# A change to a kernel

A Trainium2 kernel in Tile for eight cores. Each change is traced through the code before it is run; then its result is given, and at the end why.

## The inputs

From the reference program:

~~~python
D_MODEL = 1024
BATCH = 1
SEQ = 2048
DEPTH = 1
MLSTM_HEADS = 4
MLSTM_HEAD_DIM = 128
MLSTM_WIDTH = MLSTM_HEADS * MLSTM_HEAD_DIM
MLSTM_CHUNK = 128
N_GATES = 4 * MLSTM_HEADS
MLA_HEADS = 4
QK_NOPE = 128
QK_ROPE = 64
V_HEAD = 128
Q_LORA = 256
KV_LORA = 128
MLA_WIDTH = MLA_HEADS * V_HEAD
Q_BLOCK = 128
ROPE_THETA = 10000.0
D_MIX = MLSTM_WIDTH + MLA_WIDTH
OFF_Q = 0
OFF_K = OFF_Q + MLSTM_WIDTH
OFF_V = OFF_K + MLSTM_WIDTH
OFF_O = OFF_V + MLSTM_WIDTH
OFF_G = OFF_O + MLSTM_WIDTH
OFF_CQ = OFF_G + N_GATES
OFF_CKV = OFF_CQ + Q_LORA
OFF_KR = OFF_CKV + KV_LORA
IN_COLS = OFF_KR + QK_ROPE
D_FF = 2816
CONV_WIDTH = 3
PLE_DIM = 256
EPS = 1e-6
kernel_name = 'hybrid_mlstm_mla_convffn_block'
~~~

The reference program's inputs, by name, type and shape, before any split over the cores:

~~~text
x: bfloat16 [1, 2048, 1024]
p: bfloat16 [1, 1, 2048, 256]
ln_mix_g: bfloat16 [1, 1024]
w_in: bfloat16 [1, 1024, 2512]
b_gates: bfloat16 [1, 16]
conv_qk_w: bfloat16 [1, 3, 1024]
conv_qk_b: bfloat16 [1, 1024]
mlstm_norm_g: bfloat16 [1, 512]
q_norm_g: bfloat16 [1, 256]
w_uq: bfloat16 [1, 256, 768]
kv_norm_g: bfloat16 [1, 128]
w_ukv: bfloat16 [1, 128, 1024]
w_out: bfloat16 [1, 1024, 1024]
ln_ffn_g: bfloat16 [1, 1024]
w_up: bfloat16 [1, 1024, 5632]
conv_ffn_w: bfloat16 [1, 3, 5632]
conv_ffn_b: bfloat16 [1, 5632]
w_down: bfloat16 [1, 2816, 1024]
ple_norm_g: bfloat16 [1, 1024]
w_ple_gate: bfloat16 [1, 1024, 1024]
w_ple_proj: bfloat16 [1, 256, 1024]
ple_post_g: bfloat16 [1, 1024]
final_g: bfloat16 [1024]
~~~

## The kernel

This version passes the check below. Parts that the changes do not touch are left out, as marked.

~~~python
import numpy as np
import concourse.bass as bass
import concourse.tile as tile
from concourse import mybir
from concourse.libnrt import get_dma_mask_from_physical, logical_to_physical_core_id
from concourse.replica_groups import PhysicalAddress
F32 = mybir.dt.float32
F16 = mybir.dt.float16
BF = mybir.dt.bfloat16
AF = mybir.ActivationFunctionType
OP = mybir.AluOpType
AX = mybir.AxisListType
GROUPS = [list(range(8))]
EPS = 1e-6
NEG = -1e30
NCOL = 163
KS = 128 ** -0.5
SC = 192 ** -0.5
def input_shard_spec():
    return {"p": (None, None, ("core_a", "core_b", "hbm"), None)}
def _row(hd):
    return (hd % 2) * 32 + hd // 2
def _percore_table():
    t = np.zeros((8, 128, NCOL), np.float32)
    inv = (np.float32(10000.0) ** (-np.arange(0, 64, 2, dtype=np.float32) / np.float32(64))).astype(np.float32)
    for r in range(8):
# ... lines 27 to 32 left out
        t[r, _row(r), 136] = 1.0
        for hd in range(8):
            t[r, _row(hd), 137 + hd] = 1.0
        t[r, :, 145] = float(r > 0)
        t[r, :, 146] = float(r < 7)
        t[r, :, 147:155] = (j == r - 1)
        t[r, :, 155:163] = (j == r + 1)
    return t
def kernel(tc, ins, outs):
    nc = tc.nc
    out = outs[0]
    V, S, G, T, D = nc.vector, nc.scalar, nc.gpsimd, nc.tensor, nc.sync
    vpid = V.partition_id()
    ptab = nc.inline_tensor(_percore_table(), name="ptab")
    dneg = nc.dram_tensor("dneg", [8, 256], F32)
    dw2 = nc.dram_tensor("dw2", [8, 256], F16)
# ... lines 49 to 52 left out
    with (
        tc.sbuf_pool(name="keep", bufs=1) as K,
        tc.sbuf_pool(name="reg", bufs=1) as R,
        tc.sbuf_pool(name="wk", bufs=2) as W,
        tc.psum_pool(name="ps", bufs=1) as PS,
    ):
        BUFS = {"S": 4, "T": 2, "g": 2}
        def ps(tag, dt=F32, n=512):
            return PS.tile([128, n], dt, name="ps" + tag, tag=tag, bufs=BUFS[tag])
        def psT(dt=F16):
            return ps("T", dt, 1024)
        def bc_load(src, n, name, dt=BF, tag=None):
            t = K.tile([128, n], dt, name=name, tag=tag or name)
            D.dma_start(out=t[:], in_=src.partition_broadcast(128))
            return t
        xt = K.tile([128, 2, 1024], BF, name="xt")
        xh = K.tile([2, 1024], BF, name="xh")
        g_mix = bc_load(ins["ln_mix_g"][0], 1024, "g_mix", tag="gA")
        pid = D.partition_id()
        for b in range(2):
            D.dma_start(out=xt[:, b, :], in_=x[bass.ds(pid * 256 + b * 128, 128), :])
        w464 = R.tile([128, 8, 464], BF, name="w464", offset=32 * 1024)
        for i in range(2):
            D.dma_start(out=w464[:, i * 4:i * 4 + 4, :], in_=w_in[:, i * 4:i * 4 + 4, 2048:2512])
        D.dma_start(out=xh[0:1, :], in_=x[bass.ds((pid * 256 + 2047) % 2048, 1), :])
        D.dma_start(out=xh[1:2, :], in_=x[bass.ds((pid * 256 + 256) % 2048, 1), :])
        tab = K.tile([128, NCOL], F32, name="tab")
        D.dma_start(out=tab[:], in_=ptab[bass.ds(pid, 1), :, :].rearrange("o p c -> (o p) c"))
        bg = bc_load(ins["b_gates"][0], 16, "bg")
        qg = bc_load(ins["q_norm_g"][0], 256, "qg")
        parA_r = K.tile([33, 128], BF, name="parA_r")
        D.dma_start(out=parA_r[0:24, :], in_=ins["conv_qk_w"][0].rearrange("t (m p) -> (t m) p", p=128))
        D.dma_start(out=parA_r[24:32, :], in_=ins["conv_qk_b"][0].rearrange("(m p) -> m p", p=128))
        D.dma_start(out=parA_r[32:33, :], in_=ins["kv_norm_g"][:, :])
        wqk = R.tile([128, 8, 1024], BF, name="wqk", offset=0)
        for i in range(4):
            D.dma_start(out=wqk[:, :, i * 256:(i + 1) * 256], in_=w_in[:, :, i * 256:(i + 1) * 256])
        wukv = K.tile([128, 1024], BF, name="wukv")
        D.dma_start(out=wukv[:], in_=ins["w_ukv"][0])
        wuq = K.tile([128, 2, 768], BF, name="wuq")
        D.dma_start(out=wuq[:], in_=ins["w_uq"][0].rearrange("(k p) n -> p k n", p=128))
        mg = bc_load(ins["mlstm_norm_g"][0], 512, "mg")
        wo = R.tile([128, 8, 512], BF, name="wo", offset=16 * 1024)
        wv = R.tile([128, 8, 512], BF, name="wv", offset=24 * 1024)
        parB_r = K.tile([128, 128], BF, name="parB_r")
        parC_r = K.tile([48, 128], BF, name="parC_r")
        cfw = ins["conv_ffn_w"][0].rearrange("t (m p) -> (t m) p", p=128)
        D.dma_start(out=parB_r[:], in_=cfw[0:128, :])
        D.dma_start(out=parC_r[0:4, :], in_=cfw[128:132, :])
        D.dma_start(out=parC_r[4:48, :], in_=ins["conv_ffn_b"][0].rearrange("(m p) -> m p", p=128))
        wout = [K.tile([128, 4, 1024], BF, name=f"wout{i}", tag=f"wout{i}") for i in range(2)]
        wple = K.tile([128, 2, 1024], BF, name="wple")
        UOFF = [16, 24, 0, 8, 32]
        ups = {}
        def load_up(c):
            t = R.tile([128, 8, 512], BF, name=f"up{c}", offset=UOFF[c % 5] * 1024)
            D.dma_start(out=t[:, :, 0:256], in_=w_up[:, :, c * 256:(c + 1) * 256])
            D.dma_start(out=t[:, :, 256:512], in_=w_up[:, :, 2816 + c * 256:2816 + (c + 1) * 256])
            ups[c] = t
        id32t = K.tile([128, 128], F32, name="id32t")
        V.memset(id32t[:], 1.0)
        G.affine_select(id32t[:], id32t[:], pattern=[[1, 128]], compare_op=OP.is_equal, fill=0.0, base=0, channel_multiplier=-1)
        id32 = id32t[:]
        id16 = K.tile([128, 128], F16, name="id16")
        idb = K.tile([128, 128], BF, name="idb")
        V.tensor_copy(id16[:], id32)
        V.tensor_copy(idb[:], id32)
        phalf = K.tile([128, 1], F32, name="phalf")
        V.memset(phalf[:], -0.5)
        ones32 = K.tile([128, 256], F32, name="ones32")
        V.memset(ones32[:], 1.0)
        def rstd_of(ss, n, scale, name, eps=EPS):
            r = W.tile([128, n], F32, name=name)
            m = W.tile([128, n], F32, name=name + "m")
            V.tensor_scalar(m[:], ss, scale, eps, OP.mult, OP.add)
            G.tensor_tensor(r[:], m[:], phalf[:].to_broadcast([128, n]) if n > 1 else phalf[:], OP.pow)
            return r
        def sumsq(dst, src, n):
            j = W.tile([128, 512], BF, name="junk", tag="junk", bufs=1)
            S.activation(j[:src.shape[0], 0:n], src, AF.Square, accum_out=dst)
        zw = K.tile([128, 256], BF, name="zw")
        V.memset(zw[:], 0.0)
        def warm(ap, n=1):
            for _ in range(n):
                for i in range(0, ap.shape[1], 256):
                    n_ = min(256, ap.shape[1] - i)
                    T.matmul(ap[:, i:i + n_], zw[:, 0:128], zw[:, 0:n_], start=True, stop=True)
        warm(ps("S")[:], 15)
        dum = K.tile([128, 1], F32, name="dum")
        S.activation(dum[:], phalf[:], AF.Square)
        def norm_only(src, rs, gb, xn=None):
            if xn is None:
                xn = W.tile([128, 1024], F16, name="xn", tag="xn")
            for c in range(2):
                cs = slice(c * 512, c * 512 + 512)
                V.scalar_tensor_tensor(xn[:, cs], src[:, cs], rs, gb[:, cs], OP.mult, OP.mult)
            return xn
        def do_T(xn, xT, b):
            for c in range(2):
                tp = psT()
                for k in range(4):
                    kk = c * 4 + k
                    T.transpose(tp[:, k * 128:(k + 1) * 128], xn[:, kk * 128:(kk + 1) * 128], id16[:])
                V.tensor_copy(xT[:, c * 4:c * 4 + 4, 1 + 128 * b:129 + 128 * b], tp[:, 0:512].rearrange("p (k t) -> p k t", k=4))
        xT = K.tile([128, 8, 258], F16, name="xT")
        ssx = K.tile([128, 3], F32, name="ssx")
        V.memset(ssx[:], 1.0)
        for b in range(2):
            xnt = W.tile([128, 1024], F16, name="xn", tag="xn")
            S.activation(xnt[:].bitcast(BF), xt[:, b, :], AF.Square, accum_out=ssx[:, b:b + 1])
            rsx = rstd_of(ssx[:, b:b + 1], 1, 1.0 / 1024, "rsx")
            do_T(norm_only(xt[:, b, :], rsx[:], g_mix[:], xnt), xT, b)
        xhn = W.tile([2, 1024], F16, name="xhn", tag="xn")
        S.activation(xhn[:].bitcast(BF), xh[:], AF.Square, accum_out=ssx[0:2, 2:3])
        rsx = rstd_of(ssx[:, 2:3], 1, 1.0 / 1024, "rsx")
        G.tensor_tensor(xhn[:], xh[:], g_mix[0:2, :], OP.mult)
        G.tensor_scalar(xhn[:], xhn[:], rsx[0:2, :], None, OP.mult)
        mineA = K.tile([128, 384], F16, name="mineA")
        mine32 = K.tile([128, 131], F32, name="mine32")
        mineB = mine32[:].bitcast(F16)
        V.memset(mineB[:, 0:258], 1.0)
        V.memset(mine32[:, 129:131], 0.0)
        gpad = R.tile([128, 2, 2, 64], F32, name="gpad", offset=42 * 1024)
        V.memset(gpad[:], 0.0)
        krn = K.tile([128, 2, 64], F16, name="krn")
        cqn = K.tile([128, 2, 256], F16, name="cqn")
        cqT = K.tile([128, 2, 256], F16, name="cqT")
        def rope(dst, src, b, nh):
            c = tab[:, b * 32:b * 32 + 32]
            s = tab[:, 64 + b * 32:64 + b * 32 + 32]
            if nh > 1:
                c = c.unsqueeze(1).to_broadcast([128, nh, 32])
                s = s.unsqueeze(1).to_broadcast([128, nh, 32])
                x1, x2, sh = src[:, :, 0:32], src[:, :, 32:64], [128, nh, 32]
                d1, d2 = dst[:, :, 0:32], dst[:, :, 32:64]
            else:
                x1, x2, sh = src[:, 0:32], src[:, 32:64], [128, 32]
                d1, d2 = dst[:, 0:32], dst[:, 32:64]
            t = [W.tile(sh, F32, name=f"rp{i}_{nh}", bufs=1) for i in range(4)]
# ... lines 192 to 197 left out
        ssl = K.tile([128, 2, 2], F32, name="ssl")
        lat = []
        for b in range(2):
            pl = ps("g")
            for k in range(8):
                T.matmul(pl[:, 0:464], xT[:, k, 1 + 128 * b:129 + 128 * b], w464[:, k, :], start=k == 0, stop=k == 7)
            lat.append(pl)
        tp = psT()
        for k in range(8):
            T.transpose(tp[:, k * 2:k * 2 + 2], xhn[:, k * 128:(k + 1) * 128], id16[0:2, 0:2])
        hv = tp[:, 0:16].rearrange("p (k t) -> p k t", t=2)
        V.tensor_scalar(xT[:, :, 0:1], hv[:, :, 0:1], tab[:, 145:146], None, OP.mult)
        V.tensor_scalar(xT[:, :, 257:258], hv[:, :, 1:2], tab[:, 146:147], None, OP.mult)
        rcs = []
        for b in range(2):
# ... lines 213 to 217 left out
            j = W.tile([128, 512], BF, name="junk", tag="junk", bufs=1)
            S.activation(j[:, 0:128], pl[:, 272:400], AF.Square, scale=128 ** -0.5, accum_out=ssl[:, b, 1:2])
            S.activation(j[:, 128:384], pl[:, 16:272], AF.Square, scale=1.0 / 16, accum_out=ssl[:, b, 0:1])
            rcs.append(rstd_of(ssl[:, b, :], 2, 1.0, "rc"))
            rope(krn[:, b, :], pl[:, 400:464], b, 1)
        for b in range(2):
            V.tensor_scalar(mineB[:, 129 * b:128 + 129 * b], lat[b][:, 272:400], rcs[b][:, 1:2], None, OP.mult)
        parA = K.tile([128, 33], F32, name="parA")
# ... lines 226 to 229 left out
        kvgs = K.tile([128, 1], F32, name="kvgs")
        V.tensor_scalar(kvgs[:], kvg, SC, None, OP.mult)
        qT = R.tile([128, 8, 256], F16, name="qT", offset=92 * 1024)
        def qk_mm(m):
            pq = ps("S")
            for k in range(8):
                T.matmul(pq[:, 0:258], wqk[:, k, m * 128:(m + 1) * 128], xT[:, k, :], start=k == 0, stop=k == 7)
            return pq
        def qk_act(m, pq):
            t1 = W.tile([128, 256], F32, name="cv", tag="cv", bufs=4)
            S.activation(t1[:], pq[:, 1:257], AF.Identity, bias=parA[:, 24 + m:25 + m], scale=parA[:, 8 + m:9 + m])
            V.scalar_tensor_tensor(t1[:], pq[:, 0:256], parA[:, m:m + 1], t1[:], OP.mult, OP.add)
            V.scalar_tensor_tensor(t1[:], pq[:, 2:258], parA[:, 16 + m:17 + m], t1[:], OP.mult, OP.add)
            S.activation(qT[:, m, :], t1[:], AF.Silu)
        gr = ps("S")
        for b in range(2):
            for f in range(2):
                T.transpose(gr[0:64, (1 - f) * 256 + b * 128:(1 - f) * 256 + b * 128 + 128], gpad[:, b, f, :], id32)
        fr, ir = gr[0:64, 0:256], gr[0:64, 256:512]
        RW = [64, 256]
        ab = R.tile(RW, F32, name="ab", offset=44 * 1024)
        S.activation(ab[:], fr, AF.Abs)
        S.activation(ab[:], ab[:], AF.Exp, scale=-1.0)
        S.activation(ab[:], ab[:], AF.Ln, bias=1.0)
        pq0 = qk_mm(0)
        tp = psT()
# ... lines 256 to 261 left out
        everyA = R.tile([128, 8, 384], F16, name="everyA", offset=57 * 1024)
        every32 = R.tile([128, 8, 131], F32, name="every32", offset=63 * 1024)
        everyB = every32[:].rearrange("p r f -> p (r f)").bitcast(F16).rearrange("p (r f) -> p r f", r=8)
        D.dma_start(out=wo[:], in_=w_in[:, :, 1536:2048])
        D.dma_start(out=wv[:], in_=w_in[:, :, 1024:1536])
        mg = bc_load(ins["mlstm_norm_g"][0], 512, "mg")
        lf = ab
        V.scalar_tensor_tensor(lf[:], fr, 0.0, ab[:], OP.min, OP.subtract)
        Gr = K.tile(RW, F32, name="Gr")
        V.tensor_tensor_scan(Gr[0:32, :], ones32[0:32, :], lf[0:32, :], 0.0, OP.mult, OP.add)
        V.tensor_tensor_scan(Gr[32:64, ::-1], ones32[32:64, :], lf[32:64, ::-1], 0.0, OP.mult, OP.add)
        RT = K.tile([64, 3, 256], F32, name="RT")
        Ar = RT[:, 0, :]
        V.tensor_tensor(Ar, ir, Gr[:], OP.subtract)
        Ml = K.tile(RW, F32, name="Ml")
        V.tensor_tensor_scan(Ml[0:32, :], Ar[0:32, :], Ar[0:32, :], NEG, OP.max, OP.max)
        V.tensor_tensor_scan(Ml[32:64, ::-1], Ar[32:64, ::-1], Ar[32:64, ::-1], NEG, OP.max, OP.max)
        V.tensor_copy(mine32[0:32, 129:130], Gr[0:32, 255:256])
        V.tensor_copy(mine32[32:64, 129:130], Gr[32:64, 0:1])
        V.tensor_copy(mine32[0:32, 130:131], Ml[0:32, 255:256])
        V.tensor_copy(mine32[32:64, 130:131], Ml[32:64, 0:1])
        with tc.collective(replica_groups=GROUPS, shared_outs=[everyA[:], every32[:]], sems=2) as cc:
            inc = cc.remote_dma_broadcast_einops(everyA[:], mineA[:], remote_sem=cc.sems[0], repeat="R p f -> S p R f")
            cc.wait_inc(cc.sems[0], inc, acquire=[everyA[:]])
            inc = cc.remote_dma_broadcast_einops(every32[:], mine32[:], remote_sem=cc.sems[1], repeat="R p f -> S p R f")
            cc.wait_inc(cc.sems[1], inc, acquire=[every32[:]])
# ... lines 288 to 293 left out
        qab = R.tile([128, 4, 256], F16, name="qab", offset=34 * 1024)
        qrT = R.tile([128, 2, 4, 256], F16, name="qrT", offset=36 * 1024)
        qnp = R.tile([128, 4, 256], F16, name="qnp", offset=32 * 1024)
        wkT = K.tile([128, 4, 128], BF, name="wkT")
# ... lines 298 to 318 left out
        for b in range(2):
# ... lines 320 to 323 left out
            qr = W.tile([128, 4, 2, 64], F16, name="qr")
            qtmp = W.tile([128, 4, 64], F16, name="qtmp", bufs=1)
            prs = W.tile([128, 4, 64], F32, name="prs", bufs=1)
# ... lines 327 to 345 left out
        va = K.tile([128, 2, 4, 129], F16, name="va")
        ogm = K.tile([128, 2, 512], F16, name="ogm")
        G.memset(va[:], 1.0)
        def o_proj(b):
            po = ps("g")
            for k in range(8):
                T.matmul(po[:], xT[:, k, 1 + 128 * b:129 + 128 * b], wo[:, k, :], start=k == 0, stop=k == 7)
            th = W.tile([128, 512], F32, name="th", tag="w512")
            S.activation(th[:], po[:], AF.Tanh, scale=0.5)
            V.scalar_tensor_tensor(ogm[:, b, :], th[:], 1.0, mg[:], OP.add, OP.mult)
        def v_proj(b):
            pv = ps("g")
            for k in range(8):
                T.matmul(pv[:], xT[:, k, 1 + 128 * b:129 + 128 * b], wv[:, k, :], start=k == 0, stop=k == 7)
            V.tensor_copy(va[:, b, :, 0:128], pv[:].rearrange("p (h n) -> p h n", h=4))
# ... lines 361 to 368 left out
        pt_ = K.tile([128, 2, 256], BF, name="pt_")
        D.dma_start(out=pt_[:], in_=ins["p"][0, 0].rearrange("(b p) n -> p b n", p=128))
        D.dma_start(out=wple[:], in_=ins["w_ple_proj"][0].rearrange("(k p) n -> p k n", p=128))
        g_post = bc_load(ins["ple_post_g"][0], 1024, "g_post")
        st = {}
        tokA = K.tile([128, 2, 2, 64], F32, name="tokA")
        def tok_A0():
            nMt = K.tile([64, 1], F32, name="nMt")
            V.tensor_scalar(nMt[:], mine32[0:64, 130:131], -1.0, None, OP.mult)
            S.activation(RT[:, 1, :], Ar, AF.Exp, bias=nMt[:])
        def tok_A():
            tk = ps("g")
            for q in range(2):
                for b in range(2):
                    T.transpose(tk[:, (q * 2 + b) * 64:(q * 2 + b) * 64 + 64], RT[:, q, b * 128:b * 128 + 128], id32[0:64, 0:64])
            V.tensor_copy(tokA[:], tk[:, 0:256].rearrange("p (q b r) -> p q b r", q=2, b=2))
        def gate_scalars():
            tots = every32[0:64, :, 129:131]
            tg = K.tile([64, 8], F32, name="tg")
            V.tensor_copy(tg[:], tots[:, :, 0])
            mgs = K.tile([64, 8], F32, name="mgs")
            V.tensor_tensor(mgs[:], tots[:, :, 1], tg[:], OP.add)
            aft = K.tile([64, 8], F32, name="aft")
            V.tensor_tensor_scan(aft[0:32, :], tg[0:32, :], mgs[0:32, :], 0.0, OP.add, OP.max)
            V.tensor_tensor_scan(aft[32:64, ::-1], tg[32:64, ::-1], mgs[32:64, ::-1], 0.0, OP.add, OP.max)
            bef = K.tile([64, 8], F32, name="bef")
# ... lines 395 to 398 left out
            t8 = K.tile([64, 8], F32, name="t8")
            V.tensor_tensor(t8[:], bef[:], oh, OP.mult)
            mp = K.tile([64, 1], F32, name="mp")
            V.tensor_reduce(mp[:], t8[:], AX.X, OP.add)
            Mx = W.tile(RW, F32, name="Mx", bufs=1)
# ... lines 404 to 408 left out
            w2 = W.tile(RW, F16, name="w2", bufs=1)
            S.activation(w2[:], Mx[:], AF.Exp, bias=mp[:], scale=-1.0)
            D.dma_start(out=dw2[0:4, :], in_=w2[0:4, :])
            D.dma_start(out=dw2[4:8, :], in_=w2[32:36, :])
            sarg = K.tile([64, 2, 8], F32, name="sarg")
            V.tensor_tensor(sarg[:, 0, :], bef[:], tg[:], OP.add)
            V.tensor_tensor(sarg[:, 0, :], sarg[:, 0, :], aft[:], OP.subtract)
            V.tensor_tensor(sarg[:, 1, :], mgs[:], aft[:], OP.subtract)
            S.activation(sarg[:], sarg[:], AF.Exp)
            nMb = R.tile([128, 8, 256], F32, name="nMb", offset=68 * 1024)
            D.dma_start(out=nMb[:], in_=dneg[:, :].partition_broadcast(128))
            w2b = R.tile([128, 8, 256], F16, name="w2b", offset=48 * 1024)
            D.dma_start(out=w2b[:], in_=dw2[:, :].partition_broadcast(128))
            V.tensor_tensor(t8[:], sarg[:, 1, :], oh, OP.mult)
            sn = K.tile([64, 1], F32, name="sn")
            V.tensor_reduce(sn[:], t8[:], AX.X, OP.add)
            r16 = K.tile([64, 16], F32, name="r16")
            V.tensor_scalar(r16[:, 0:8], sarg[:, 0, :], tab[0:64, 136:137], None, OP.mult)
            V.tensor_scalar(r16[:, 8:16], tab[0:64, 137:145], sn[:], None, OP.mult)
            V.tensor_tensor(Mx[:], Gr[:], Mx[:], OP.add)
            V.tensor_scalar(Mx[:], Mx[:], -1.0, 85.0, OP.mult, OP.min)
            S.activation(Mx[:], Mx[:], AF.Exp)
            st.update(nMb=nMb, w2b=w2b, r16=r16, Mx=Mx)
        def gate_bc():
            r16, Mx = st["r16"], st["Mx"]
            pw = ps("g")
            T.matmul(pw[:, 0:16], ones32[0:64, 0:128], r16[:], start=True, stop=True)
            for b in range(2):
                T.transpose(pw[:, 64 + b * 64:128 + b * 64], Mx[:, b * 128:b * 128 + 128], id32[0:64, 0:64])
            wb = K.tile([128, 16], F32, name="wb")
            V.tensor_copy(wb[:], pw[:, 0:16])
            flo = K.tile([128, 2, 4, 2], F32, name="flo")
            for b in range(2):
                V.tensor_copy(flo[:, b], pw[:, 64 + b * 64:128 + b * 64].rearrange("p (d z) -> p z d", d=2)[:, 0:4, :])
            st.update(wb=wb, flo=flo)
        kw = [[None, None], [None, None]]
        def kw_step(b):
            tp = psT()
            for h in range(4):
                T.transpose(tp[:, h * 128:(h + 1) * 128], qT[:, 4 + h, b * 128:(b + 1) * 128], id16[:])
            for d in range(2):
                t = R.tile([128, 4, 128], F16, name=f"kw{b}{d}", offset=(82 + 2 * b + d) * 1024)
                V.scalar_tensor_tensor(
                    t[:], tp[:, 0:512].rearrange("p (h n) -> p h n", h=4), KS,
                    tokA[:, 1, b, d * 32:d * 32 + 4].unsqueeze(2).to_broadcast([128, 4, 128]), OP.mult, OP.mult)
                kw[b][d] = t
        GRP = ((0, 1, 2), (3, 4, 5), (6, 7))
        Cm = R.tile([128, 8, 129], F16, name="Cm", offset=86 * 1024)
        Call = R.tile([128, 8, 129], F16, name="Call", offset=40 * 1024)
        def c_step(gi):
            grp = GRP[gi]
            pc = ps("g")
            for i, hd in enumerate(grp):
                h, d = hd // 2, hd % 2
                for b in range(2):
                    T.matmul(pc[:, i * 129:(i + 1) * 129], kw[b][d][:, h, :], va[:, b, h, :], start=b == 0, stop=b == 1)
            n = len(grp)
            V.tensor_tensor(Cm[:, grp[0]:grp[0] + n, :], pc[:, 0:n * 129].rearrange("p (i n) -> p i n", i=n),
                            st["wb"][:, 8 + grp[0]:8 + grp[0] + n].unsqueeze(2).to_broadcast([128, n, 129]), OP.mult)
        def c_send():
            with tc.collective(replica_groups=GROUPS, shared_outs=[Call[:]], sems=1) as cc:
                (recv,) = cc.sems
                inc = cc.remote_dma_broadcast_einops(Call[:], Cm[:], remote_sem=recv, rearrange="R p S f -> S p R f")
                cc.wait_inc(recv, inc, acquire=[Call[:]])
        Cp = R.tile([128, 8, 129], F16, name="Cp", offset=42 * 1024 + 256)
        C16 = R.tile([128, 8, 129], F16, name="C16", offset=45 * 1024)
        def prefix():
            G.memset(Cp[:], 0.0)
            wb = st["wb"]
            dirn = vpid % 2
            for i in range(7):
                cur = dirn * (7 - 2 * i) + i
                nxt = dirn * (5 - 2 * i) + (i + 1)
                V.scalar_tensor_tensor(
                    Cp[:, bass.ds(nxt, 1), :], Cp[:, bass.ds(cur, 1), :], wb[:, bass.ds(cur, 1)],
                    Call[:, bass.ds(cur, 1), :], OP.mult, OP.add)
            with tc.collective(replica_groups=GROUPS, shared_outs=[C16[:]], sems=1) as cc:
                (recv,) = cc.sems
                inc = cc.remote_dma_broadcast_einops(C16[:], Cp[:], remote_sem=recv, rearrange="R p S f -> S p R f")
                cc.wait_inc(recv, inc, acquire=[C16[:]])
        PTm = R.tile([128, 8, 384], F16, name="PTm", offset=76 * 1024)
        Em = {}
        def e_step(h):
            nMb = st["nMb"]
            for d in range(2):
                hd = 2 * h + d
                Em[hd] = W.tile([128, 384], F16, name="Em", tag="Em", bufs=4)
                for s in range(2):
                    lo, hi = (s * 128, 256) if d == 0 else (0, (s + 1) * 128)
                    n = hi - lo
                    o = (0 if s == 0 else 256) if d == 0 else (0 if s == 0 else 128)
                    mk = W.tile([128, 256], F32, name="mk", tag="mk")
                    if d == 0:
                        G.affine_select(mk[:, 0:n], nMb[:, d * 4 + h, lo:hi], pattern=[[1, n]], compare_op=OP.is_ge,
                                        fill=NEG, base=0, channel_multiplier=-1)
                    else:
                        G.affine_select(mk[:, 0:n], nMb[:, d * 4 + h, lo:hi], pattern=[[-1, n]], compare_op=OP.is_ge,
                                        fill=NEG, base=s * 128, channel_multiplier=1)
                    S.activation(Em[hd][:, o:o + n], mk[:, 0:n], AF.Exp, bias=tokA[:, 0, s, d * 32 + h:d * 32 + h + 1])
        def pt_step(h):
            pk = ps("g")
            for s in range(2):
                T.matmul(pk[:, s * 256:(s + 1) * 256], qT[:, 4 + h, s * 128:(s + 1) * 128], qT[:, h, :], start=True, stop=True)
            f, w = 2 * h, 2 * h + 1
            V.scalar_tensor_tensor(PTm[:, f, 0:256], pk[:, 0:256], KS, Em[f][:, 0:256], OP.mult, OP.mult)
            V.scalar_tensor_tensor(PTm[:, f, 256:384], pk[:, 384:512], KS, Em[f][:, 256:384], OP.mult, OP.mult)
            V.scalar_tensor_tensor(PTm[:, w, 0:128], pk[:, 0:128], KS, Em[w][:, 0:128], OP.mult, OP.mult)
            V.scalar_tensor_tensor(PTm[:, w, 128:384], pk[:, 256:512], KS, Em[w][:, 128:384], OP.mult, OP.mult)
        def qs_step():
            w2b = st["w2b"]
            for d in range(2):
                G.tensor_tensor(w2b[:, d * 4:d * 4 + 4, :], w2b[:, d * 4:d * 4 + 4, :], qT[:, 0:4, :], OP.mult)
        yT = K.tile([128, 8, 256], F16, name="yT")
        Xs = {}
        def out_grp(b, gi):
            ts = slice(b * 128, (b + 1) * 128)
            grp = GRP[gi]
            if gi == 0:
                Xs[b] = R.tile([128, 4, 2, 128], F16, name="X", offset=88 * 1024 + 64 + b * 2048 - b * 64)
            X = Xs[b]
            n = len(grp)
            pa = ps("g")
            for i, hd in enumerate(grp):
                h, d = hd // 2, hd % 2
                o = pa[:, i * 129:(i + 1) * 129]
                if d == 0:
                    terms = [(0, 0)] if b == 0 else [(128, 0), (256, 1)]
                else:
                    terms = [(0, 0), (128, 1)] if b == 0 else [(256, 1)]
                for q, (c0, s) in enumerate(terms):
                    T.matmul(o, PTm[:, hd, c0:c0 + 128], va[:, s, h, :], start=q == 0, stop=False)
                T.matmul(o, st["w2b"][:, d * 4 + h, ts], C16[:, hd, :], start=False, stop=True)
            rec = W.tile([128, 3], F32, name="rec")
            den = pa[:, 0:n * 129].rearrange("p (i n) -> p i n", n=129)[:, :, 128]
            fl = st["flo"][:, b].rearrange("p h d -> p (h d)")[:, grp[0]:grp[0] + n]
            V.tensor_copy(rec[:, 0:n], den)
            V.scalar_tensor_tensor(rec[:, 0:n], rec[:, 0:n], -1.0, rec[:, 0:n], OP.mult, OP.max)
            V.tensor_tensor(rec[:, 0:n], rec[:, 0:n], fl, OP.max)
            V.reciprocal(rec[:, 0:n], rec[:, 0:n])
            for i, hd in enumerate(grp):
                S.mul(X[:, hd // 2, hd % 2, :], pa[:, i * 129:i * 129 + 128], rec[:, i:i + 1])
        def out_fin(b):
            X = Xs[b]
            hh = W.tile([128, 4, 128], F32, name="hh", tag="w512")
            G.tensor_tensor(hh[:], X[:, :, 0, :], X[:, :, 1, :], OP.add)
            s4 = W.tile([128, 4], F32, name="s4")
# ... lines 555 to 557 left out
            ya = W.tile([128, 512], F16, name="ya")
            if b == 0:
                G.tensor_tensor(hh[:], hh[:], r4[:].unsqueeze(2).to_broadcast([128, 4, 128]), OP.mult)
                G.tensor_tensor(ya[:], hh[:].rearrange("p h n -> p (h n)"), ogm[:, b, :], OP.mult)
            else:
                for h in range(4):
                    V.scalar_tensor_tensor(ya[:, h * 128:(h + 1) * 128], hh[:, h, :], r4[:, h:h + 1], ogm[:, b, h * 128:(h + 1) * 128], OP.mult, OP.mult)
            return ya
        def out_T(b, ya):
            tp = psT()
            for h in range(4):
                T.transpose(tp[:, h * 128:(h + 1) * 128], ya[:, h * 128:(h + 1) * 128], id16[:])
            V.tensor_copy(yT[:, 0:4, b * 128:(b + 1) * 128], tp[:, 0:512].rearrange("p (h t) -> p h t", h=4))
        oT = R.tile([128, 4, 256], F16, name="oT", offset=32 * 1024)
        Pq, PTq, ots, nms, al = {}, {}, {}, {}, {}
        def s_half(q, g, mx4):
            h, b = q // 2, q % 2
            qs = slice(b * 128, (b + 1) * 128)
            cs = slice(g * 4, g * 4 + 4)
            banks = []
            for blk in range(2):
                sp = ps("S")
                T.matmul(sp[:], qab[:, h, qs], everyA[:, cs, blk * 128:blk * 128 + 128], start=True, stop=False)
                T.matmul(sp[:], qrT[:, blk, h, qs], everyA[:, cs, 256:384], start=False, stop=True)
                V.tensor_reduce(mx4[:, g * 2 + blk:g * 2 + blk + 1], sp[:], AX.X, OP.max)
                banks.append(sp)
            nm = W.tile([128, 1], F32, name="nm", bufs=6)
            V.tensor_reduce(nm[:], mx4[:, 0:g * 2 + 2], AX.X, OP.max, negate=True)
            nms[q, g] = nm
            if g == 0:
                Pq[q] = R.tile([128, 4, 512], F16, name="Pq", offset=(q % 2) * 4096)
            for blk in range(2):
                S.activation(Pq[q][:, g * 2 + blk, :], banks[blk][:], AF.Exp, bias=nm[:])
            if g == 1:
                al[q] = W.tile([128, 1], F32, name="al", bufs=3)
                S.activation(al[q][:], nms[q, 0][:], AF.Exp, bias=nm[:], scale=-1.0)
        def t_grp(q, g):
            if g == 0:
                PTq[q] = R.tile([128, 2, 8, 128], F16, name="PTq", offset=8192 + (q % 2) * 4096)
            tp = psT()
            for i in range(8):
                T.transpose(tp[:, i * 128:(i + 1) * 128], Pq[q][:, g * 2 + i // 4, (i % 4) * 128:(i % 4) * 128 + 128], id16[:])
            (V.tensor_copy if g == 0 else S.copy)(PTq[q][:, g], tp[:].rearrange("p (i n) -> p i n", i=8))
        def pv(q):
            po = ps("g")
            warm(po[:, 258:512], 3)
            for i in range(16):
                half, blk, j = i // 8, (i // 4) % 2, i % 4
                T.matmul(po[:, half * 129:half * 129 + 129], PTq[q][:, half, blk * 4 + j, :], everyB[:, half * 4 + j, 129 * blk:129 * blk + 129],
                         start=i % 8 == 0, stop=i % 8 == 7)
            po0 = W.tile([128, 129], F32, name="po0", bufs=1)
            S.mul(po0[:], po[:, 0:129], al[q][:])
            V.tensor_tensor(po0[:], po0[:], po[:, 129:258], OP.add)
            rd = W.tile([128, 1], F32, name="rd")
            V.reciprocal(rd[:], po0[:, 128:129])
            ots[q] = W.tile([128, 128], F16, name="ot")
            V.tensor_scalar(ots[q][:], po0[:, 0:128], rd[:], None, OP.mult)
        def o_fin(q):
            h, b = q // 2, q % 2
            tp = psT()
            T.transpose(tp[:, 0:128], ots[q][:], id16[:])
            S.mul(oT[:, h, b * 128:(b + 1) * 128], tp[:, 0:128], kvg)
        def w_uv(h, cols=slice(0, 256)):
            py = ps("g")
            n = cols.stop - cols.start
            T.matmul(py[:, 0:n], wukv[:, h * 256 + 128:h * 256 + 256], oT[:, h, cols], start=True, stop=True)
            S.copy(yT[:, 4 + h, cols], py[:, 0:n])
        parF = K.tile([128, 176], F32, name="parF")
        def par_ffn():
            tp = psT(BF)
            T.transpose(tp[:, 0:128], parB_r[:], idb[:])
            T.transpose(tp[:, 128:176], parC_r[:], idb[0:48, 0:48])
            V.tensor_copy(parF[:], tp[:, 0:176])
        ya_ = {}
        fill = {
            -1: [lambda: v_proj(0), lambda: v_proj(1), tok_A, gate_scalars, lambda: load_up(0), lambda: load_up(1)],
            0: [lambda: kw_step(0), lambda: kw_step(1), gate_bc, lambda: c_step(0)],
            1: [lambda: c_step(1), lambda: c_step(2), c_send, lambda: e_step(0)],
            2: [lambda: e_step(1), lambda: pt_step(0), qs_step],
            3: [prefix, lambda: pt_step(1), lambda: e_step(2)],
            4: [lambda: pt_step(2), lambda: e_step(3), par_ffn],
            5: [lambda: pt_step(3), lambda: [out_grp(0, g) for g in range(3)]],
            6: [lambda: ya_.update({0: out_fin(0)}), lambda: [out_grp(1, g) for g in range(3)]],
            7: [lambda: out_T(0, ya_[0]), lambda: ya_.update({1: out_fin(1)})],
        }
        g_ple = bc_load(ins["ple_norm_g"][0], 1024, "g_ple", tag="gA")
        tok_A0()
        for q in range(-1, 8):
            nq = q + 1
            if nq < 8:
                mx4 = W.tile([128, 4], F32, name="mx4")
            for g in range(2):
                if nq < 8:
                    s_half(nq, g, mx4)
                if q >= 0:
                    t_grp(q, g)
            if q >= 1:
                pv(q - 1)
            if q >= 2:
                o_fin(q - 2)
                if (q - 2) % 2 == 1:
                    w_uv((q - 2) // 2)
            for f in fill.get(q, []):
                f()
        o_fin(6)
        w_uv(3, slice(0, 128))
        pv(7)
        h1 = K.tile([128, 2, 1024], F32, name="h1")
        xT2 = K.tile([128, 8, 258], F16, name="xT2", tag="xT")
        ss2 = K.tile([128, 2, 2], F32, name="ss2")
        xn2 = {}
        def out_mm(pw, b, c, ks, first, last):
            for k in ks:
                T.matmul(pw[:], yT[:, k, b * 128:(b + 1) * 128], wout[k // 4][:, k % 4, c * 512:(c + 1) * 512], start=k == first, stop=k == last)
        def out_ew(b, c, pw):
            cs = slice(c * 512, (c + 1) * 512)
            V.tensor_tensor(h1[:, b, cs], pw[:], xt[:, b, cs], OP.add)
            sumsq(ss2[:, b, c:c + 1], h1[:, b, cs], 512)
        def out_norm(b):
            s1 = W.tile([128, 1], F32, name="s1")
            V.tensor_tensor(s1[:], ss2[:, b, 0:1], ss2[:, b, 1:2], OP.add)
            rs2 = rstd_of(s1[:], 1, 1.0 / 1024, "rs2")
            xn2[b] = norm_only(h1[:, b, :], rs2[:], g_ffn[:])
        pw = [ps("S"), ps("S")]
        for c in range(2):
            out_mm(pw[c], 0, c, [4, 5, 6, 0, 1, 2, 3], 4, 7)
        o_fin(7)
        for c in range(2):
            out_mm(pw[c], 0, c, [7], 4, 7)
            out_ew(0, c, pw[c])
        w_uv(3, slice(128, 256))
        out_norm(0)
        out_T(1, ya_[1])
        for c in range(2):
            pw1 = ps("S")
            out_mm(pw1, 1, c, [4, 5, 6, 7, 0, 1, 2, 3], 4, 3)
            out_ew(1, c, pw1)
        out_norm(1)
        ppn = K.tile([128, 2, 1024], F16, name="ppn")
        pT = K.tile([128, 2, 256], BF, name="pT")
# ... lines 698 to 703 left out
        def ple_mm(b):
            pps[b] = [ps("S"), ps("S")]
            for c in range(2):
                for k in range(2):
                    T.matmul(pps[b][c][:], pT[:, k, b * 128:(b + 1) * 128], wple[:, k, c * 512:(c + 1) * 512], start=k == 0, stop=k == 1)
        def ple_ew(b):
            pp = pps[b]
            sp2 = W.tile([128, 2], F32, name="sp2")
            for c in range(2):
                sumsq(sp2[:, c:c + 1], pp[c][:], 512)
            sp1 = W.tile([128, 1], F32, name="sp1")
            V.tensor_tensor(sp1[:], sp2[:, 0:1], sp2[:, 1:2], OP.add)
            rp = rstd_of(sp1[:], 1, 4.0 / 1024, "rp", eps=4 * EPS)
            for c in range(2):
                V.scalar_tensor_tensor(ppn[:, b, c * 512:(c + 1) * 512], pp[c][:], rp[:], g_post[:, c * 512:(c + 1) * 512], OP.mult, OP.mult)
        hw_ = ps("T")
        warm(hw_[:], 2)
        do_T(xn2[0], xT2, 0)
        ple_mm(0)
        ple_mm(1)
        warm(hw_[:], 2)
        do_T(xn2[1], xT2, 1)
        ed = K.tile([128, 2, 8], F16, name="ed")
        V.tensor_copy(ed[:, 0, :], xT2[:, :, 1])
        V.tensor_copy(ed[:, 1, :], xT2[:, :, 256])
        eda = K.tile([128, 8, 16], F16, name="eda")
# ... lines 730 to 733 left out
        ple_ew(0)
        ple_ew(1)
        gT = R.tile([128, 22, 256], BF, name="gT", offset=84 * 1024 + 256)
        wdn = R.tile([128, 22, 1024], BF, name="wdn", offset=40 * 1024)
        for c in range(2, 5):
            load_up(c)
        tags = ["g", "S", "S", "S", "g", "S"]
        ntag = [0]
        def up_w(m, gv, k):
            c, i = m // 2, m % 2
            return ups[c][:, k, gv * 256 + i * 128:gv * 256 + i * 128 + 128]
        def up_conv(m, pus):
            halves = []
            for gv in range(2):
                pu = pus[gv]
                ch = gv * 22 + m
                t1 = W.tile([128, 256], F32, name="cvf", tag="cv", bufs=4)
                S.activation(t1[:], pu[:, 1:257], AF.Identity, bias=parF[:, 132 + ch:133 + ch], scale=parF[:, 44 + ch:45 + ch])
                V.scalar_tensor_tensor(t1[:], pu[:, 0:256], parF[:, ch:ch + 1], t1[:], OP.mult, OP.add)
                V.scalar_tensor_tensor(t1[:], pu[:, 2:258], parF[:, 88 + ch:89 + ch], t1[:], OP.mult, OP.add)
                halves.append(t1)
            S.activation(halves[0][:], halves[0][:], AF.Silu)
            G.tensor_tensor(gT[:, m, :], halves[0][:], halves[1][:], OP.mult)
        early = {}
        for m in range(3):
            early[m] = []
            if m == 0:
                hw_ = ps("T")
            for gv in range(2):
                pu = ps("S" if m else "g")
                for k in range(8):
                    T.matmul(pu[:, 1:257], up_w(m, gv, k), xT2[:, k, 1:257], start=k == 0, stop=k == 7)
                early[m].append(pu)
        warm(hw_[:], 5)
        et = K.tile([128, 2, 8, 8], F32, name="et")
        V.tensor_tensor(et[:, 0].rearrange("p k j -> p j k"), eda[:, :, 8:16], tab[:, 147:155].unsqueeze(2).to_broadcast([128, 8, 8]), OP.mult)
        V.tensor_tensor(et[:, 1].rearrange("p k j -> p j k"), eda[:, :, 0:8], tab[:, 155:163].unsqueeze(2).to_broadcast([128, 8, 8]), OP.mult)
        ev = K.tile([128, 2, 8], F32, name="ev")
        V.tensor_reduce(ev[:], et[:], AX.X, OP.add)
        V.tensor_copy(xT2[:, :, 0], ev[:, 0, :])
        V.tensor_copy(xT2[:, :, 257], ev[:, 1, :])
# ... lines 775 to 781 left out
        WDN_AT = (3, 5, 7, 8, 10, 12, 13, 15, 17, 18)
        for m in range(3, 22):
            pus = []
            for gv in range(2):
                pu = ps(tags[ntag[0] % 6])
                ntag[0] += 1
                for k in range(8):
                    T.matmul(pu[:, 0:258], up_w(m, gv, k), xT2[:, k, :], start=k == 0, stop=k == 7)
                pus.append(pu)
            up_conv(m, pus)
            if m % 2 == 1 and m // 2 + 5 < 11:
# ... lines 793 to 799 left out
        wgate = R.tile([128, 8, 1024], BF, name="wgate", offset=16 * 1024)
# ... lines 801 to 803 left out
        xT3 = K.tile([128, 8, 258], BF, name="xT3", tag="xT")
        ss3 = K.tile([128, 2, 2], F32, name="ss3")
        ssf = K.tile([128, 2, 4], F32, name="ssf")
        V.memset(ssf[:], 0.0)
        xn3 = {}
        def down(b, c):
            cs = slice(c * 512, (c + 1) * 512)
            pd = ps("S")
            for k in range(22):
                T.matmul(pd[:], gT[:, k, b * 128:(b + 1) * 128], wdn[:, k, cs], start=k == 0, stop=k == 21)
            V.tensor_tensor(h1[:, b, cs], pd[:], h1[:, b, cs], OP.add)
            sumsq(ss3[:, b, c:c + 1], h1[:, b, cs], 512)
            if c == 0:
                xn3[b] = W.tile([128, 1024], BF, name="xn3", tag="xn")
            V.tensor_tensor(xn3[b][:, cs], h1[:, b, cs], g_ple[:, cs], OP.mult)
        def t3(b, c):
            tp = psT(BF)
            for k in range(4):
                kk = c * 4 + k
                T.transpose(tp[:, k * 128:(k + 1) * 128], xn3[b][:, kk * 128:(kk + 1) * 128], idb[:])
            V.tensor_copy(xT3[:, c * 4:c * 4 + 4, 1 + 128 * b:129 + 128 * b], tp[:, 0:512].rearrange("p (k t) -> p k t", k=4))
        rh3 = {}
        def norm3(b):
            s1 = W.tile([128, 1], F32, name="s1")
            V.tensor_tensor(s1[:], ss3[:, b, 0:1], ss3[:, b, 1:2], OP.add)
            rh3[b] = rstd_of(s1[:], 1, 4.0 / 1024, "rs3", eps=4 * EPS)
        pzs = {}
        def gate_mm(b, c, ks):
            cs = slice(c * 512, (c + 1) * 512)
            if ks[0] == 0:
                pzs[b, c] = ps("g")
            for k in ks:
                T.matmul(pzs[b, c][:], xT3[:, k, 1 + b * 128:129 + b * 128], wgate[:, k, cs], start=k == 0, stop=k == 7)
        def tanh_of(b, c, i=0, n=1):
            w = 512 // n
            if i == 0:
                th = W.tile([128, w], F32, name="th2", tag="w512")
            else:
                th = R.tile([128, w], F32, name="th3", offset=88 * 1024 + 256)
            S.activation(th[:], pzs[b, c][:, i * w:(i + 1) * w], AF.Tanh, scale=rh3[b][:])
            return th
        def gate_ew(b, c, th, i=0, n=1):
            w = 512 // n
            cs = slice(c * 512 + i * w, c * 512 + (i + 1) * w)
            V.scalar_tensor_tensor(th[:], th[:], 1.0, ppn[:, b, cs], OP.add, OP.mult)
            (V if b == 0 or n > 1 else G).tensor_tensor(h1[:, b, cs], h1[:, b, cs], th[:], OP.add)
            sumsq(ssf[:, b, 2 * c + i:2 * c + i + 1], h1[:, b, cs], w)
        def gate(b, c):
            gate_mm(b, c, range(8))
            gate_ew(b, c, tanh_of(b, c))
        def final(b, cc):
            s1 = W.tile([128, 1], F32, name="s1")
            V.tensor_reduce(s1[:], ssf[:, b, :], AX.X, OP.add)
            rsf = rstd_of(s1[:], 1, 1.0 / 1024, "rsf")
            fo = W.tile([128, 1024], BF, name="fo", tag="xn")
# ... lines 859 to 888 left out
        fin0 = [R.tile([128, 8, 512], BF, name=f"fin0{c}", offset=c * 8192) for c in range(2)]
        fin1 = [K.tile([128, 2, 8, 256], BF, name=f"fin1{c}", tag=f"wout{c}") for c in range(2)]
# ... lines 891 to 894 left out
        with tc.collective(replica_groups=GROUPS, shared_outs=[f[:] for f in fin0 + fin1], sems=6) as cc:
# ... lines 896 to 908 left out
            hg = R.tile([128, 2, 512], F32, name="hg", offset=84 * 1024 + 256)
# ... lines 910 to 920 left out
~~~

## The check

Each version is built for the chip and then run in the instruction-level simulator with its race detector on. The run must end, and the outputs must be finite and agree with the reference within bounds. A version can fail by a data race, a semaphore race, a deadlock, NaN or inf, wrong values, a read of memory that it has not written, or a refusal by the build. The simulator fills memory that was never written with NaN and refuses most reads of bytes that still belong to an earlier tile. Tile gives a tile its slot at its first write; tiles of one tag take their slots in the order in which the code first writes them, while other ready work may be reordered; a deadlock over slots is found when the kernel is built.

## Change 1, to the kernel above

~~~diff
--- before.py
+++ after.py
@@ -56,8 +56,18 @@
         tc.sbuf_pool(name="wk", bufs=2) as W,
         tc.psum_pool(name="ps", bufs=1) as PS,
     ):
-        BUFS = {"S": 4, "T": 2, "g": 2}
+        BUFS = {"S": 2, "T": 2, "g": 2}
+        half = []
+        def ps2():
+            half.clear()
+            return PS.tile([128, 1024], F32, name="psS", tag="S", bufs=2)
         def ps(tag, dt=F32, n=512):
+            if tag == "S":
+                if half:
+                    return half.pop()
+                t = ps2()
+                half.append(t[:, 512:1024])
+                return t[:, 0:512]
             return PS.tile([128, n], dt, name="ps" + tag, tag=tag, bufs=BUFS[tag])
         def psT(dt=F16):
             return ps("T", dt, 1024)
@@ -71,11 +81,11 @@
         pid = D.partition_id()
         for b in range(2):
             D.dma_start(out=xt[:, b, :], in_=x[bass.ds(pid * 256 + b * 128, 128), :])
+        D.dma_start(out=xh[0:1, :], in_=x[bass.ds((pid * 256 + 2047) % 2048, 1), :])
+        D.dma_start(out=xh[1:2, :], in_=x[bass.ds((pid * 256 + 256) % 2048, 1), :])
         w464 = R.tile([128, 8, 464], BF, name="w464", offset=32 * 1024)
         for i in range(2):
             D.dma_start(out=w464[:, i * 4:i * 4 + 4, :], in_=w_in[:, i * 4:i * 4 + 4, 2048:2512])
-        D.dma_start(out=xh[0:1, :], in_=x[bass.ds((pid * 256 + 2047) % 2048, 1), :])
-        D.dma_start(out=xh[1:2, :], in_=x[bass.ds((pid * 256 + 256) % 2048, 1), :])
         tab = K.tile([128, NCOL], F32, name="tab")
         D.dma_start(out=tab[:], in_=ptab[bass.ds(pid, 1), :, :].rearrange("o p c -> (o p) c"))
         bg = bc_load(ins["b_gates"][0], 16, "bg")
@@ -137,7 +147,7 @@
                 for i in range(0, ap.shape[1], 256):
                     n_ = min(256, ap.shape[1] - i)
                     T.matmul(ap[:, i:i + n_], zw[:, 0:128], zw[:, 0:n_], start=True, stop=True)
-        warm(ps("S")[:], 15)
+        warm(ps2()[:, 0:512], 15)
         dum = K.tile([128, 1], F32, name="dum")
         S.activation(dum[:], phalf[:], AF.Square)
         def norm_only(src, rs, gb, xn=None):
@@ -163,9 +173,10 @@
             rsx = rstd_of(ssx[:, b:b + 1], 1, 1.0 / 1024, "rsx")
             do_T(norm_only(xt[:, b, :], rsx[:], g_mix[:], xnt), xT, b)
         xhn = W.tile([2, 1024], F16, name="xhn", tag="xn")
-        S.activation(xhn[:].bitcast(BF), xh[:], AF.Square, accum_out=ssx[0:2, 2:3])
+        G.tensor_tensor(xhn[:], xh[:], g_mix[0:2, :], OP.mult)
+        xhj = R.tile([2, 1024], BF, name="xhj", offset=92 * 1024)
+        S.activation(xhj[:], xh[:], AF.Square, accum_out=ssx[0:2, 2:3])
         rsx = rstd_of(ssx[:, 2:3], 1, 1.0 / 1024, "rsx")
-        G.tensor_tensor(xhn[:], xh[:], g_mix[0:2, :], OP.mult)
         G.tensor_scalar(xhn[:], xhn[:], rsx[0:2, :], None, OP.mult)
         mineA = K.tile([128, 384], F16, name="mineA")
         mine32 = K.tile([128, 131], F32, name="mine32")
@@ -202,6 +213,7 @@
             for k in range(8):
                 T.matmul(pl[:, 0:464], xT[:, k, 1 + 128 * b:129 + 128 * b], w464[:, k, :], start=k == 0, stop=k == 7)
             lat.append(pl)
+        warm(ps2()[:, 0:512], 6)
         tp = psT()
         for k in range(8):
             T.transpose(tp[:, k * 2:k * 2 + 2], xhn[:, k * 128:(k + 1) * 128], id16[0:2, 0:2])
@@ -497,14 +509,10 @@
                     lo, hi = (s * 128, 256) if d == 0 else (0, (s + 1) * 128)
                     n = hi - lo
                     o = (0 if s == 0 else 256) if d == 0 else (0 if s == 0 else 128)
-                    mk = W.tile([128, 256], F32, name="mk", tag="mk")
-                    if d == 0:
-                        G.affine_select(mk[:, 0:n], nMb[:, d * 4 + h, lo:hi], pattern=[[1, n]], compare_op=OP.is_ge,
-                                        fill=NEG, base=0, channel_multiplier=-1)
-                    else:
-                        G.affine_select(mk[:, 0:n], nMb[:, d * 4 + h, lo:hi], pattern=[[-1, n]], compare_op=OP.is_ge,
-                                        fill=NEG, base=s * 128, channel_multiplier=1)
-                    S.activation(Em[hd][:, o:o + n], mk[:, 0:n], AF.Exp, bias=tokA[:, 0, s, d * 32 + h:d * 32 + h + 1])
+                    S.activation(Em[hd][:, o:o + n], nMb[:, d * 4 + h, lo:hi], AF.Exp, bias=tokA[:, 0, s, d * 32 + h:d * 32 + h + 1])
+                    dg = Em[hd][:, o:o + 128] if d == 0 else Em[hd][:, o + n - 128:o + n]
+                    sg = 1 if d == 0 else -1
+                    G.affine_select(dg, dg, pattern=[[sg, 128]], compare_op=OP.is_ge, fill=0.0, base=0, channel_multiplier=-sg)
         def pt_step(h):
             pk = ps("g")
             for s in range(2):
@@ -570,24 +578,23 @@
             V.tensor_copy(yT[:, 0:4, b * 128:(b + 1) * 128], tp[:, 0:512].rearrange("p (h t) -> p h t", h=4))
         oT = R.tile([128, 4, 256], F16, name="oT", offset=32 * 1024)
         Pq, PTq, ots, nms, al = {}, {}, {}, {}, {}
-        def s_half(q, g, mx4):
+        def s_half(q, g):
             h, b = q // 2, q % 2
             qs = slice(b * 128, (b + 1) * 128)
             cs = slice(g * 4, g * 4 + 4)
-            banks = []
+            sp = ps2()
             for blk in range(2):
-                sp = ps("S")
-                T.matmul(sp[:], qab[:, h, qs], everyA[:, cs, blk * 128:blk * 128 + 128], start=True, stop=False)
-                T.matmul(sp[:], qrT[:, blk, h, qs], everyA[:, cs, 256:384], start=False, stop=True)
-                V.tensor_reduce(mx4[:, g * 2 + blk:g * 2 + blk + 1], sp[:], AX.X, OP.max)
-                banks.append(sp)
+                o = sp[:, blk * 512:(blk + 1) * 512]
+                T.matmul(o, qab[:, h, qs], everyA[:, cs, blk * 128:blk * 128 + 128], start=True, stop=False)
+                T.matmul(o, qrT[:, blk, h, qs], everyA[:, cs, 256:384], start=False, stop=True)
             nm = W.tile([128, 1], F32, name="nm", bufs=6)
-            V.tensor_reduce(nm[:], mx4[:, 0:g * 2 + 2], AX.X, OP.max, negate=True)
+            V.tensor_reduce(nm[:], sp[:], AX.X, OP.max, negate=True)
+            if g == 1:
+                V.tensor_tensor(nm[:], nm[:], nms[q, 0][:], OP.min)
             nms[q, g] = nm
             if g == 0:
                 Pq[q] = R.tile([128, 4, 512], F16, name="Pq", offset=(q % 2) * 4096)
-            for blk in range(2):
-                S.activation(Pq[q][:, g * 2 + blk, :], banks[blk][:], AF.Exp, bias=nm[:])
+            S.activation(Pq[q][:, g * 2:g * 2 + 2, :].rearrange("p a n -> p (a n)"), sp[:], AF.Exp, bias=nm[:])
             if g == 1:
                 al[q] = W.tile([128, 1], F32, name="al", bufs=3)
                 S.activation(al[q][:], nms[q, 0][:], AF.Exp, bias=nm[:], scale=-1.0)
@@ -644,11 +651,9 @@
         tok_A0()
         for q in range(-1, 8):
             nq = q + 1
-            if nq < 8:
-                mx4 = W.tile([128, 4], F32, name="mx4")
             for g in range(2):
                 if nq < 8:
-                    s_half(nq, g, mx4)
+                    s_half(nq, g)
                 if q >= 0:
                     t_grp(q, g)
             if q >= 1:
@@ -737,7 +742,7 @@
         wdn = R.tile([128, 22, 1024], BF, name="wdn", offset=40 * 1024)
         for c in range(2, 5):
             load_up(c)
-        tags = ["g", "S", "S", "S", "g", "S"]
+        tags = ["S", "S", "S", "S", "g", "g"]
         ntag = [0]
         def up_w(m, gv, k):
             c, i = m // 2, m % 2
~~~

### Trace

1. The hunks in order.
 - `BUFS["S"]` goes from 4 to 2. `ps2()` gives a [128,1024] F32 tile, and `ps("S")` hands out its halves in turn through `half`.
 - The two `xh` loads move ahead of `w464`.
 - The first `warm` takes `ps2()[:, 0:512]`.
 - The `xhn` product moves up. The square's junk output goes to a new `xhj` in R at 92 KiB, 2048 bytes per partition.
 - A second `warm` of 6 on a `ps2()` follows the `lat` matmuls.
 - `e_step` drops `mk` and masks `Em` after the exponential.
 - `s_half` uses one two-bank tile, one reduce, one `min` and one exponential; `mx4` goes.
 - `tags` for the FFN is reordered.

2. PSUM space. S takes 2 × 4096 B, which is four banks. T is 1024 F16, or 512 F32 in `hw_`, which is 2048 B, two of them. g is two banks. The sum is 8 banks, exactly the PSUM. The halves begin at columns 0 and 512, so each is one whole 2 KiB bank. The Trainium skill's PSUM page says that `first_mm` clears only the bank it writes, so a group in one half leaves the bits of the other alone.

3. Does `half` ever hand out a stale half? The list holds at most one entry. An empty list makes a tile, `ps2()` clears, the upper half is appended and the lower returned; the next call pops. `half.clear()` in `ps2()` drops a leftover half for good. Each half is therefore given out at most once. After the two warm tiles, `gr` is the lower half of tile 3 and `pq0 = qk_mm(0)` its upper half. Callers slice the result (`pq[:, 0:258]`, `gr[0:64, ...]`, `pw[:]`), which a sliced view allows, as `id32` and `hv` show.

4. Can pairing tie slots into a cycle? Tile 3 is freed after the `gr` readers and `qk_act(0, pq0)`. `qk_act` reads only its half and `parA`, nothing from a later S tile. Lines 256 to 345 are partly left out, so the order of the other S users there is unseen. In the attention loop only `s_half` takes S: two `ps2()` tiles per q. The next q's first tile needs the earlier g=0 tile freed, by its reduce and exponential, neither of which needs the newer tile. The exponential does need Pq's region, which is freed by `t_grp`: for q=2, `Pq` at offset 0 follows `t_grp(0, 1)`, issued earlier. No circle appears.

5. Parity after the loop. `ps2()` left `half` empty. `pw` is a pair, the two `pw1` a pair, `pps[0]` and `pps[1]` a pair each. The early m=1 and m=2 take a pair each, with m=0 on g. Do the early tiles wait properly? They take the slots of `pps[0]` and `pps[1]`, freed by `ple_ew(0)` and `ple_ew(1)`, which need no up matmul. This assumes that left-out lines 698 to 703 take no S.

6. The FFN loop. m=3 takes S,S; m=4 S,S; m=5 g,g; m=6 S,S again; m=21 (calls 36 and 37) S,S. Every m holds one tile or the two g banks, so `up_conv(m)` frees a whole slot. m=3 needs the m=1 pair freed; the early tiles' finishing is in lines 775 to 781, left out. The S total is 26, even, so `down(0,0)` starts a pair. With the old tags m=3 would straddle g and S; the new order keeps the pairs aligned.

7. `xhn`. `G.tensor_tensor(xhn[:], xh[:], g_mix[0:2, :])` is now the first write of the third "xn" tile, whose slot comes from the b=0 `xnt` after its transposes. The square writes `xhj` and `ssx[0:2, 2:3]`; `rstd_of` reads that column, whose other partitions hold 1.0 from the memset. `G.tensor_scalar` then scales in place. Previously the junk shared `xhn`, so the product had to follow the square; separate bytes remove that need.

8. Does `xhj` at 92–94 KiB meet live data? `qT` lies at 92–96 KiB and is first written by `S.activation(qT[:, m, :], ...)`, later and on the same engine, with the tile release between them. `gT` (84.25 to 95.25 KiB) is later still. The other printed offsets end at or below 92 KiB: `X` for b=1 ends exactly there. Nobody reads `xhj`. Closed by the absence of any reader and by the release before `qT`.

9. The inserted `warm` writes tile 2 from `zw`, memset earlier. Six rounds of two 256-column matmuls fit one bank. It is never read, and both its write and the next use of that slot begin on TensorE.

10. `s_half` shapes. Each matmul writes `o`, 512 columns, one bank; moving operand 4×128 = 512. The groups are `start=True` then `stop=True` per half. `V.tensor_reduce(nm[:], sp[:], ...)` reads 1024 columns across two banks; the skill's advanced page says trn2 can read several PSUM banks in one instruction, and ScalarE's page allows 4K of free size from PSUM. The output `Pq[q][:, g*2:g*2+2, :]` flattens to 1024 contiguous F16.

11. Values. g=0: nm = −max of group 0, as before. g=1: nm = min(−max1, −max0) = −max(all), as before. `al = exp(−nm0 + nm1)` is unchanged. `nm` has 6 buffers at two per q; `nms[q, 0]` is read within the same q. The removed `mx4` has no reader left.

12. `e_step` mask, d=0: columns begin at t = s·128, so `dg` is the first 128; keep c − p ≥ 0, the old condition. For s=0, columns 128..255 always passed. d=1: the last 128 of n, t = s·128 + c; old test s·128 + p − t = p − c ≥ 0, and sg = −1 gives that. For s=1 the first 128 always passed. Em slices: o=0,n=256; o=256,n=128; o=0,n=128; o=128,n=256. All inside 384.

13. Can the unmasked exponential overflow? For masked pairs A_s − M_t may be positive, and F16 overflows above about 11. The fill is a selection of 0.0, not a product, so an inf there is replaced before `pt_step` reads `Em`. Whether it occurs depends on gate values not shown; a strict check of intermediates would be the only way it bites. The select is in place, SBUF only, legal for GpSimd; Tile orders ScalarE, GpSimd, then the VectorE read.

14. Moving the `xh` loads changes only queue order; both bytes and readers are the same.

15. Weighing. No certain fault is found. The riskiest new access is the unmasked exponential into `Em`, closed by `G.affine_select(dg, dg, ..., fill=0.0, ...)`; next is the pairing of S halves around left-out lines. The forecast is that it passes.

Verdict before the run: it passes the check (chance of passing: 83 in 100).

### Result

The version produced NaN or inf.

~~~text
concourse.bass_interp.WorkerFailure: Worker process crashed during simulation: 1 (exit code 1), 2 (exit code 1), 3 (exit code 1), 4 (exit code 1), 5 (exit code 1), 6 (exit code 1), 7 (exit code 1), 8 (exit code 1)
Worker 1 raised bass_rust.NonfiniteError: Em_896 has 4553 nonfinite elements, 27.789306640625%
(The other workers' errors are in this exception's `raised`, and on stderr.)
~~~

## Trying a fix

Step 13 found the overflow and dismissed it. In `Em_896`, 4553 of a 128 × 128 block's 16384 elements are nonfinite, the printed 27.789306640625%. The mask must therefore precede the exponential; selecting in place in `nMb` keeps `mk` out and the select 128 columns wide.

~~~diff
--- before.py
+++ after.py
@@ -506,12 +506,12 @@
                 hd = 2 * h + d
                 Em[hd] = W.tile([128, 384], F16, name="Em", tag="Em", bufs=4)
-                for s in range(2):
+                for s in ((0, 1) if d == 0 else (1, 0)):
                     lo, hi = (s * 128, 256) if d == 0 else (0, (s + 1) * 128)
                     n = hi - lo
                     o = (0 if s == 0 else 256) if d == 0 else (0 if s == 0 else 128)
+                    dg = nMb[:, d * 4 + h, s * 128:s * 128 + 128]
+                    sg = 1 if d == 0 else -1
+                    G.affine_select(dg, dg, pattern=[[sg, 128]], compare_op=OP.is_ge, fill=NEG, base=0, channel_multiplier=-sg)
                     S.activation(Em[hd][:, o:o + n], nMb[:, d * 4 + h, lo:hi], AF.Exp, bias=tokA[:, 0, s, d * 32 + h:d * 32 + h + 1])
-                    dg = Em[hd][:, o:o + 128] if d == 0 else Em[hd][:, o + n - 128:o + n]
-                    sg = 1 if d == 0 else -1
-                    G.affine_select(dg, dg, pattern=[[sg, 128]], compare_op=OP.is_ge, fill=0.0, base=0, channel_multiplier=-sg)
         def pt_step(h):
             pk = ps("g")
~~~

Masked arguments become about -1e30, so their exponentials are 0, as in the passing kernel. Selecting in place destroys 128 columns, so d=1 takes s=1 first: it reads columns 0 to 127 before s=0 masks them, and d=0 keeps its order. Heads and directions use separate rows of `nMb`, and Tile orders each select after the earlier read. No space is added. What remains is a later fault, such as S pairing around left-out lines, that the early stop hid. Chance of passing: 86 in 100.

The patched version passed the check.

The pass confirms that masking before `AF.Exp` cures the overflow, with both selects and the d=1 order tested together; the version was not run on a chip. "The mask must therefore precede the exponential" is too strong: capping the argument before `AF.Exp` could also serve. The patch gives up selecting after the exponential, and each direction's second select now waits for the first exponential's read of `nMb`.

## Why change 1 failed

The rule that decides the case comes from the message: a nonfinite intermediate can end the run, even where no output would hold it. Before the change, `fill=NEG` into `mk` ahead of `AF.Exp` made the discarded entries 0. On a chip the select would likely put 0.0 over each inf before `pt_step` reads `Em`, so that only the checker objects (not run).

The trace in hindsight. Step 13 reached the right lines and then let them go. That no strict check of intermediates runs was assumed, although the check's list of failures names NaN or inf without limiting it to the outputs. It also leaned on "gate values not shown"; the removed lines do not give those values either, but their order of mask and exponential made them harmless, so the overflow had to be ruled out and not left open.

Step 15 rightly named the unmasked exponential the riskiest access, but repeated the error by closing it with a later `G.affine_select(dg, dg, ...)`, a line that runs only after the inf has been stored. Step 12's index work is right, but it shows equality after the select only; the patched version reuses the same diagonal blocks on `nMb`. Its pass also bears out that the S pairing of steps 3 to 6, the other risk that step 15 named, does not fail the check.

To carry over. When a mask moves from before an exponential to after it, bound the argument over the discarded entries too and compare it with the output dtype's range; a later select does not hide an inf from a check of intermediates.
